# A change to a kernel

A Trainium2 kernel in Tile. Each change is traced through the code before it is run; then its result is given, and at the end why.

## The inputs

From the reference program:

~~~python
D_MODEL = 1024
BATCH = 1
SEQ = 256
DEPTH = 2
HEAD_DIM = 64
ROPE_THETA = 10000.0
NEG_INF = -1e30
BIG_SCORE = 1e30
LN_EPS = 1e-5
Q_BLOCK = 128
A_HEADS = 4
A_VDIM = 2 * HEAD_DIM
B_HEADS = 8
B_KV_HEADS = 2
IDX_HEADS = 4
IDX_DIM = 64
DSA_TOPK = 256
DSA_Q_CHUNK = 64
C_HEADS = 8
MOBA_BLOCK = 256
MOBA_TOPK = 3
MOBA_Q_CHUNK = 16
D_HEADS = 8
D_KV_HEADS = 2
NSA_CMP_LEN = 32
NSA_CMP_STRIDE = 16
NSA_SLC_BLOCK = 64
NSA_SLC_TOPK = 16
NSA_WINDOW = 512
NSA_PHI_HIDDEN = 256
NSA_Q_CHUNK = 32
F_DENSE = 2816
N_EXPERTS = 8
TOP_K = 2
F_EXPERT = 3584
MOE_BLOCK = 256
DN_ALPHA = (2 * DEPTH) ** 0.25
DN_BETA = (8 * DEPTH) ** -0.25
N_EVEN = (DEPTH + 1) // 2
N_ODD = DEPTH // 2
A_QK = A_HEADS * 2 * HEAD_DIM
A_V = A_HEADS * A_VDIM
B_Q = B_HEADS * HEAD_DIM
B_KV = B_KV_HEADS * HEAD_DIM
I_Q = IDX_HEADS * IDX_DIM
EVEN_SIZES = (A_QK, A_QK, A_V, B_Q, B_KV, B_KV, I_Q, IDX_DIM, IDX_HEADS)
P_EVEN = sum(EVEN_SIZES)
D_MIX_EVEN = A_V + B_Q
C_QKV = C_HEADS * HEAD_DIM
def setup_inputs(seed: int = 0) -> dict:
    key = jax.random.key(seed)
    keys = iter(jax.random.split(key, 32))
    def nrm(shape, scale):
        return jax.random.normal(next(keys), shape, F32) * scale
    d = D_MODEL
    return {
        'x': nrm((BATCH, SEQ, d), 1.0),
        'ev_w_in': nrm((N_EVEN, d, P_EVEN), d ** -0.5),
        'ev_w_out': nrm((N_EVEN, D_MIX_EVEN, d), D_MIX_EVEN ** -0.5 * DN_BETA),
        'dif_lambda': nrm((N_EVEN, 4, HEAD_DIM), 0.1),
        'dif_subln': 1.0 + nrm((N_EVEN, A_VDIM), 0.05),
        'ffd_w_gate': nrm((N_EVEN, d, F_DENSE), d ** -0.5),
        'ffd_w_up': nrm((N_EVEN, d, F_DENSE), d ** -0.5),
        'ffd_w_down': nrm((N_EVEN, F_DENSE, d), F_DENSE ** -0.5 * DN_BETA),
        'od_w_in': nrm((N_ODD, d, P_ODD), d ** -0.5),
        'od_w_out': nrm((N_ODD, D_MIX_ODD, d), D_MIX_ODD ** -0.5 * DN_BETA),
        'nsa_gate_b': nrm((N_ODD, D_HEADS * 3), 0.01),
        'nsa_pe': nrm((N_ODD, 2, NSA_CMP_LEN, HEAD_DIM), 0.1),
        'nsa_phi_w1': nrm((N_ODD, 2, NSA_CMP_LEN * HEAD_DIM, NSA_PHI_HIDDEN), (NSA_CMP_LEN * HEAD_DIM) ** -0.5),
        'nsa_phi_w2': nrm((N_ODD, 2, NSA_PHI_HIDDEN, HEAD_DIM), NSA_PHI_HIDDEN ** -0.5),
        'moe_w_router': nrm((N_ODD, d, N_EXPERTS), d ** -0.5),
        'moe_b_router': nrm((N_ODD, N_EXPERTS), 0.01),
        'moe_w_gate': nrm((N_ODD, N_EXPERTS, d, F_EXPERT), d ** -0.5),
        'moe_w_up': nrm((N_ODD, N_EXPERTS, d, F_EXPERT), d ** -0.5),
        'moe_w_down': nrm((N_ODD, N_EXPERTS, F_EXPERT, d), F_EXPERT ** -0.5 * DN_BETA),
        'ln_mix_g': 1.0 + nrm((DEPTH, d), 0.05),
        'ln_mix_b': nrm((DEPTH, d), 0.02),
        'ln_ffn_g': 1.0 + nrm((DEPTH, d), 0.05),
        'ln_ffn_b': nrm((DEPTH, d), 0.02),
    }
def setup_inputs(seed=0):
    import zlib
    import numpy as np
    out = dict(_drawn_inputs(seed))
    spreads = {}
    factors = {'dif_lambda': 8.0,
     'dif_subln': 4.201,
     'nsa_gate_b': 64.0,
     'nsa_pe': 6.195,
     'moe_b_router': 21.673}
    for name, (base, spread) in spreads.items():
        noise = np.random.default_rng([zlib.crc32(name.encode()), seed]).standard_normal(out[name].shape)
        drawn = base * np.exp(spread * noise) if base else spread * noise
        out[name] = jnp.asarray(drawn.astype(out[name].dtype))
    for name, factor in factors.items():
        out[name] = (out[name] * factor).astype(out[name].dtype)
    return out
~~~

## The kernel

This version passes the check below. Parts that the changes do not touch are left out, as marked.

~~~python
import math
from contextlib import ExitStack, contextmanager, nullcontext
import concourse.bass as bass
import concourse.tile as tile
from concourse import mybir
from concourse._compat import with_exitstack
F32 = mybir.dt.float32
F32R = mybir.dt.float32r
BF16 = mybir.dt.bfloat16
U32 = mybir.dt.uint32
I32 = mybir.dt.int32
AF = mybir.ActivationFunctionType
ALU = mybir.AluOpType
AX = mybir.AxisListType
P = 128
S = 256
D = 1024
NT = 2
KD = D // P
NEG = -1e30
GONE = -3e38
F_DENSE = 2816
NE = 8
F_EXP = 3584
EPS = 1e-5
ALPHA = 4 ** 0.25
LAM_INIT = 0.8 - 0.6 * math.exp(0.0)
TOPK = 64
NCMP = 15
TPG = 1
NRAW = 4
NSPLIT = 5
NRAW2 = 21
@with_exitstack
def hybrid_kernel(ctx, tc, x, ev_w_in, ev_w_out, dif_lambda, dif_subln, ffd_w_gate, ffd_w_up, ffd_w_down,
# ... lines 36 to 39 left out
    PSUM = bass.MemoryType.PSUM
    def mkpool(name, bufs=1, side="left", **kw):
        return tc.tile_pool(name=name, bufs=bufs, side=side, reuse_waits="tile", **kw)
    const = ctx.enter_context(mkpool("const"))
    wraw = ctx.enter_context(mkpool("wraw", NRAW))
    act = ctx.enter_context(mkpool("act"))
    wsplit = ctx.enter_context(mkpool("wsplit", NSPLIT))
    fctx = ctx.enter_context(ExitStack())
    split_pools = [wsplit] * NSPLIT
    nsplit = [0]
    NEXTRA = 2 * (8 - NSPLIT)
    @contextmanager
    def products_in_order():
        traced = nc.cur_bb.bb.instructions
        last = traced[-1]
        yield
        start = next(k for k in reversed(range(len(traced))) if traced[k] is last) + 1
        todo = [i for i in traced[start:] if i.engine == mybir.EngineType.PE]
        for a, b in zip(todo, todo[1:]):
            tc.add_manual_dep(b, a.name, mybir.DependencyInfo(mybir.DependencyClass.NoSync,
                                                              mybir.DependencyReason.DATA), reason="in order")
    @contextmanager
    def more_raw(name, n, first=0):
        with mkpool(name, n) as pool:
            raw_pools.append((pool, n))
            nraw[0] = first
            yield
            raw_pools.pop()
            nraw[0] = 0
    @contextmanager
    def more_split(name, side="left", first=0):
        with mkpool(name, 8 - NSPLIT, side) as pool:
            split_pools.extend([pool] * (8 - NSPLIT))
            nsplit[0] = first
            yield
            del split_pools[NSPLIT:]
            nsplit[0] = 0
    lnp = fctx.enter_context(mkpool("lnp"))
    fr = fctx.enter_context(mkpool("fr"))
    raw_pools = [(wraw, NRAW)]
    nraw = [0]
    xt = act.tile([P, NT, D], F32, tag="res", name="x0", bufs=2)
    rt = fr.tile([P, NT, 5, 32], F32, name="rt")
    colrow = const.tile([P, P], F32, name="colrow")
    nc.gpsimd.iota(colrow, pattern=[[1, P]], base=0, channel_multiplier=-1, allow_small_or_imprecise_dtypes=True)
    ident = const.tile([P, P], F32, name="ident")
    nc.vector.tensor_scalar(ident, colrow, 0.0, None, op0=ALU.is_equal)
    identb = const.tile([P, P], BF16, name="identb")
    nc.vector.tensor_copy(identb, ident)
    causalb = const.tile([P, P], BF16, name="causalb")
    nc.vector.tensor_scalar(causalb, colrow, 0.0, NEG, op0=ALU.is_gt, op1=ALU.mult)
    loads = []
    def raw_tile():
        n = nraw[0] % sum(b for _, b in raw_pools)
        nraw[0] += 1
        for pool, b in raw_pools:
            if n < b:
                return pool.tile([P, 1024], F32, tag="raw", name="raw")
            n -= b
    def load_raw(src, kt, n):
        raws = []
        step = max(1, min(kt, 1024 // n))
        for k0 in range(0, kt, step):
            kk = min(step, kt - k0)
            raw = raw_tile()
            rv = raw[:, :kk * n]
            ld = nc.sync.dma_start(rv.rearrange("p (k n) -> p k n", n=n),
                                   src[k0 * P:(k0 + kk) * P, :].rearrange("(k p) n -> p k n", p=P))
            loads.append(ld.ins)
            raws.append((rv, kk, n))
        return raws
    def behind(ins):
        return tc.issue_after(ins) if ins is not None else nullcontext()
    def split_w(raws, after=()):
        ps_ = []
        for i, (rv, kk, n) in enumerate(raws):
# ... lines 116 to 118 left out
            wh = pool.tile([P, 1024], F32R, tag="wh", name="wh")
            wl = pool.tile([P, 1024], F32R, tag="wl", name="wl")
            nc.scalar.copy(wh[:, :w], rv)
            with behind(after[i] if i < len(after) else None):
                nc.vector.tensor_tensor(wl[:, :w], rv, wh[:, :w].bitcast(F32), ALU.subtract)
            for k in range(0, w, n):
                ps_.append((wh[:, k:k + n], wl[:, k:k + n]))
        return ps_
    def load_w(src, kt, n, after=()):
        return split_w(load_raw(src, kt, n), after)
    def mm3(ps, pairs, first=True, last=True):
        n = len(pairs)
        for i, ((ah, al), (wh, wl)) in enumerate(pairs):
            nc.tensor.matmul(ps, ah, wh, start=first and i == 0, stop=False)
            nc.tensor.matmul(ps, ah, wl, start=False, stop=False)
            nc.tensor.matmul(ps, al, wh, start=False, stop=last and i == n - 1)
    lowed = []
    def split_psum(hi, lo, ps, scale=None):
        if scale is None:
            nc.scalar.copy(hi, ps)
            lowed.append(nc.vector.tensor_tensor(lo, ps, hi.bitcast(F32), ALU.subtract).ins)
        else:
            nc.scalar.activation(hi, ps, AF.Copy, scale=scale)
            nc.vector.scalar_tensor_tensor(lo, ps, scale, hi.bitcast(F32), op0=ALU.mult, op1=ALU.subtract)
    def transposed(pool, tag, src, hi, lo, n):
        for i0 in range(0, n, 4):
            m = min(4, n - i0)
            ps = pool.tile([P, 4, P], F32, tag=tag, name="tps")
            for i in range(m):
                nc.tensor.transpose(ps[:, i], src[:, (i0 + i) * P:(i0 + i + 1) * P], ident)
            split_psum(hi[:, i0:i0 + m], lo[:, i0:i0 + m], ps[:, :m])
    def parts_tiles():
        return [(fr.tile([P, KD, P], F32R, tag="xTh", name="xTh", bufs=3),
                 fr.tile([P, KD, P], F32R, tag="xTl", name="xTl", bufs=3)) for _ in range(NT)]
    def parts(tiles, k):
        return tiles[0][:, k], tiles[1][:, k]
    def x_parts(src):
        ts = (fr.tile([P, KD, P], F32R, tag="xTh", name="xTh", bufs=3),
              fr.tile([P, KD, P], F32R, tag="xTl", name="xTl", bufs=3))
        transposed(at, "sp", src, ts[0], ts[1], KD)
        return [parts(ts, k) for k in range(KD)]
    def rsqrt(pool, v, scale, eps, w):
        y = pool.tile([P, w], F32, tag="rsq_y", name="rsq_y", bufs=2)
        q = pool.tile([P, w], F32, tag="rsq_q", name="rsq_q", bufs=2)
        m = pool.tile([P, w], F32, tag="rsq_m", name="rsq_m", bufs=2)
        nc.vector.tensor_scalar(m, v, -0.5 * scale, -0.5 * eps, op0=ALU.mult, op1=ALU.add)
        nc.vector.tensor_scalar(q.bitcast(I32), m.bitcast(I32), 1, 2, op0=ALU.logical_shift_left,
                                op1=ALU.logical_shift_right)
        nc.vector.tensor_scalar(y.bitcast(I32), q.bitcast(I32), -1.0, float(0x5f3759df - 0x00400000),
                                op0=ALU.mult, op1=ALU.add)
        for _ in range(3):
            if w == 1:
                nc.vector.tensor_scalar(q, y, y, m, op0=ALU.mult, op1=ALU.mult)
                nc.vector.tensor_scalar(y, q, 1.5, y, op0=ALU.add, op1=ALU.mult)
            else:
                nc.vector.tensor_tensor(q, y, y, ALU.mult)
                nc.vector.tensor_tensor(q, q, m, ALU.mult)
                nc.vector.scalar_tensor_tensor(y, q, 1.5, y, op0=ALU.add, op1=ALU.mult)
        return y
    def ln_rows(l, i, q=nc.gpsimd, alloc=None):
        g, b = [alloc() if alloc else lnp.tile([P, D], F32, tag=n, name=n) for n in ("lng", "lnb")]
        gv, bv_ = ((ln_mix_g, ln_mix_b), (ln_ffn_g, ln_ffn_b))[i]
        q.dma_start(g, gv[l:l + 1, :].to_broadcast([P, D]))
        q.dma_start(b, bv_[l:l + 1, :].to_broadcast([P, D]))
        return g, b
    def layer_stats(z):
        st = act.tile([P, 2, 6], F32, tag="ln_st", name="ln_st", bufs=2)
        mv = act.tile([P, 2], F32, tag="ln_mv", name="ln_mv", bufs=2)
        for h in range(2):
            nc.vector.bn_stats(st[:, h], z[:, h * 512:(h + 1) * 512])
        nc.vector.bn_aggr(mv, st.rearrange("p a b -> p (a b)"))
        return mv[:, 0:1], rsqrt(act, mv[:, 1:2], 1.0, EPS, 1)
    normed = []
    def normalize(z, mu, r, g, b, y):
        cs = [slice(h * 512, (h + 1) * 512) for h in range(2)]
        for c in cs:
            nc.vector.scalar_tensor_tensor(y[:, c], z[:, c], mu, g[:, c], op0=ALU.subtract, op1=ALU.mult)
        for c in cs:
            last = nc.vector.scalar_tensor_tensor(y[:, c], y[:, c], r, b[:, c], op0=ALU.mult, op1=ALU.add)
        normed.append(last.ins)
    def layer_norm(z, g, b, y=None):
        mu, r = layer_stats(z)
        normalize(z, mu, r, g, b, z if y is None else y)
        return mu, r
    mm = fctx.enter_context(mkpool("mm", 2, space=PSUM))
    at = fctx.enter_context(mkpool("at", 2, space=PSUM))
    TAGS = ("sps", "ips", "hps", "dtps", "x3ps", "lg")
    def bank(shape=(P, 512), name="bk"):
        return at.tile(list(shape), F32, tag="sp" if name in TAGS else "at", name=name)
    def mbank(name, tag="mm"):
        return mm.tile([P, 512], F32, tag=tag, name=name)
# ... lines 210 to 223 left out
    def mixer_out(ws, mp_, res, y, t, order, z=None):
        z = y[:, t] if z is None else z
        ps = [mbank("mops", "mo") for _ in range(2)]
        for i in order:
            for c in range(2):
                mm3(ps[c], [(parts(mp_[t], k), ws[c][k]) for k in range(4 * i, 4 * i + 4)],
                    first=i == order[0], last=i == order[1])
        for c in range(2):
            cs = slice(c * 512, (c + 1) * 512)
            nc.vector.scalar_tensor_tensor(z[:, cs], res[:, t, cs], ALPHA, ps[c], op0=ALU.mult, op1=ALU.add)
        return layer_norm(z, *gb, y[:, t])
    def project(xp, src, n, consume, raws=None, after=()):
        w = split_w(raws or load_raw(src, KD, n), after)
        for t in range(NT):
            ps = mbank("mmps")
            mm3(ps[:, :n], list(zip(xp[t], w)))
            consume(t, ps)
    def rope(pool, ps, nh, t, dst, scaled=False, gqa=False):
# ... lines 242 to 245 left out
        a = pool.tile([P, 8, 2, 32], F32, tag="rope_a", name="rope_a", bufs=2)
        u = pool.tile([P, 8, 2, 32], F32, tag="rope_u", name="rope_u", bufs=2)
# ... lines 248 to 259 left out
    def evac(dst, src):
        flip[0] ^= 1
        if flip[0]:
            nc.scalar.copy(dst, src)
        else:
            nc.vector.tensor_copy(dst, src)
    def to_heads(dst, srcs, t):
        ps = bank((P, 4, P), "hps")
        for i, s in enumerate(srcs):
            nc.tensor.transpose(ps[:, i], s, ident)
        evac(dst[:, :, t * P:(t + 1) * P], ps[:, :len(srcs)])
    def to_blocks(dst, srcs, t):
        ps = bank((P, 4, P), "hps")
        for i, s in enumerate(srcs):
            nc.tensor.transpose(ps[:, i], s, ident)
        for half in range(2):
            r = slice(half * 64, half * 64 + 64)
            evac(dst[r, :, half, t * P:(t + 1) * P], ps[r, :len(srcs)])
    def blocks_tile(pool, n, name):
        b = pool.tile([P, n, 2, S], F32, name=name)
        nc.gpsimd.memset(b[0:64, :, 1], 0.0)
        nc.gpsimd.memset(b[64:128, :, 0], 0.0)
        return b
    def pairs_of(r):
        return [r[:, i * P:(i + 1) * P] for i in range(r.shape[-1] // P)]
    def softmax8(pool, qT, kb_, kslot, qt, maskb, sums):
        nk = (qt + 1) * P
        ns = 512 // (2 * nk)
        nm = pool.tile([P, 8], F32, tag="nm", name="nm", bufs=3)
        e = [pool.tile([P, 4, S], F32, tag="e", name="e", bufs=NE_) for _ in range(2)]
# ... lines 290 to 303 left out
    def scale8(e, f, nk):
        for i in range(8):
            ei = e[i // 4][:, i % 4, :nk]
            nc.vector.tensor_scalar(ei, ei, f[:, i:i + 1], None, op0=ALU.mult)
    def pv_T(pool, oT, e, qt, vsl, shared, first=True, last=True):
        for kb in range(qt + 1):
            for half in range(2):
# ... lines 311 to 313 left out
                pT = pool.tile([P, 4, P], F32, tag="pT", name="pT", bufs=3)
# ... lines 315 to 323 left out
    def weighted(pool, q, kb_, kslot, qt, maskb, gate_=None):
        sums = pool.tile([P, 8], F32, tag="sums", name="sums", bufs=3)
        e = softmax8(pool, q, kb_, kslot, qt, maskb, sums)
        rs = pool.tile([P, 8], F32, tag="rs", name="rs", bufs=3)
        nc.vector.reciprocal(rs, sums)
        if gate_ is not None:
            nc.vector.tensor_tensor(rs.rearrange("p (r g) -> p r g", g=2), rs.rearrange("p (r g) -> p r g", g=2),
                                    gate_, ALU.mult)
        scale8(e, rs, (qt + 1) * P)
        return e
    wr = const.tile([P, KD, NE], F32, name="wr")
    br = const.tile([P, NE], F32, name="br")
# ... lines 336 to 346 left out
    NE_ = 4
    bkB = blocks_tile(ap, 1, "bkB")
    bv = ap.tile([P, NT, P], F32, name="bv")
    iqT = ap.tile([P, 2, S], F32, name="iqT")
    ikB = blocks_tile(ap, 1, "ikB")
    iw = ap.tile([P, NT, 4], F32, name="iw")
    bqT = ap.tile([P, 4, S], F32, name="bqT")
    aqT = ap.tile([P, 4, S], F32, name="aqT")
    akB = blocks_tile(ap, 4, "akB")
    av = ap.tile([P, NT, 512], F32, name="av")
    roped = lambda: ap.tile([P, 512], F32, tag="roped", name="roped", bufs=2)
    def c_b(t, ps):
        r = roped()
        rope(ap, ps[:, 0:128], 2, t, r[:, 0:128])
        rope(ap, ps[:, 256:512], 4, t, r[:, 256:512])
        nc.scalar.copy(bv[:, t], ps[:, 128:256])
        to_blocks(bkB, [r[:, 0:128]], t)
        to_heads(iqT, [r[:, 256:384], r[:, 384:512]], t)
    def c_i(t, ps):
        r = roped()
        rope(ap, ps[:, 0:64], 1, t, r[:, 0:64])
        nc.vector.tensor_copy(r[:, 64:128], r[:, 0:64])
        nc.vector.tensor_copy(iw[:, t], ps[:, 64:68])
        to_blocks(ikB, [r[:, 0:128]], t)
    def c_rope(to, dst, scaled, gqa=False):
        def f(t, ps):
            r = roped()
            rope(ap, ps, 8, t, r, scaled, gqa)
            to(dst, pairs_of(r), t)
        return f
# ... lines 377 to 379 left out
    for qt in range(NT):
        nk = (qt + 1) * P
        rl = ap.tile([P, 4, S], F32, tag="e", name="rl", bufs=NE_)
# ... lines 383 to 389 left out
        sc = ap.tile([P, S], F32, tag="score", name="score", bufs=2)
# ... lines 391 to 395 left out
        m8 = ap.tile([P, 8], F32, tag="m8", name="m8", bufs=2)
        for _ in range(TOPK // 8):
            nc.vector.max(m8, sc[:, :nk])
            nc.vector.match_replace(sc[:, :nk], m8, sc[:, :nk], GONE)
        sb = ap.tile([P, nk], BF16, name=f"selb{qt}")
# ... lines 401 to 403 left out
    def dsa_probs(qt):
        return weighted(ap, bqT, bkB, lambda s: 0, qt, selb[qt])
    def dsa_out(qt, e):
        oT = mbank("oT", "mo").rearrange("p (s q) -> p s q", q=P)
        pv_T(ap, oT, e, qt, lambda g, kb: bv[:, kb, g * 64:g * 64 + 64], True)
        split_psum(mixp[qt][0][:, 4:8], mixp[qt][1][:, 4:8], oT)
    def diff_probs(qt):
        nk = (qt + 1) * P
        sums = ap.tile([P, 8], F32, tag="sums", name="sums", bufs=3)
        e = softmax8(ap, aqT, akB, lambda s: s, qt, causalb, sums)
        rs = ap.tile([P, 8], F32, tag="rs", name="rs", bufs=3)
        nc.vector.reciprocal(rs, sums)
        cf = ap.tile([P, 4], F32, tag="cf", name="cf", bufs=2)
        nc.vector.scalar_tensor_tensor(cf, sums[:, 0::2], nlam, rs[:, 1::2], op0=ALU.mult, op1=ALU.mult)
        w = ap.tile([P, 4, S], F32, tag="dw", name="dw", bufs=2)
# ... lines 419 to 423 left out
    def diff_out(qt, w, rs):
        o = mbank("ops", "mo").rearrange("p (s q) -> p s q", q=P)
        for kb in range(qt + 1):
# ... lines 427 to 429 left out
            pT = ap.tile([P, 4, P], F32, tag="pT", name="pT", bufs=3)
# ... lines 431 to 434 left out
        ms = ap.tile([P, 4], F32, tag="ms", name="ms", bufs=2)
        sq = ap.tile([P, 4, P], F32, tag="rope_a", name="sq", bufs=2)
# ... lines 437 to 439 left out
        rq = ap.tile([P, 4], F32, tag="rq", name="rq", bufs=2)
# ... lines 441 to 444 left out
        on = ap.tile([P, 4, P], F32, tag="rope_u", name="on", bufs=2)
# ... lines 446 to 450 left out
    x1 = act.tile([P, NT, D], F32, tag="res", name="x1", bufs=2)
# ... lines 452 to 455 left out
    lam4 = ap.tile([P, 4, 64], F32, name="lam4")
    subln = ap.tile([P, 1], F32, name="subln")
# ... lines 458 to 460 left out
    lamp = ap.tile([P, 2, 64], F32, name="lamp")
    nc.vector.tensor_tensor(lamp, lam4[:, 0::2], lam4[:, 1::2], ALU.mult)
    lams = ap.tile([P, 2], F32, name="lams")
    nc.vector.tensor_reduce(lams, lamp, axis=AX.X, op=ALU.add)
    nc.scalar.activation(lams, lams, AF.Exp)
    nlam = ap.tile([P, 1], F32, name="nlam")
# ... lines 467 to 487 left out
    x2 = act.tile([P, NT, D], F32, tag="res", name="x2", bufs=2)
    with more_split("splitf", "right", NSPLIT), mkpool("ffn") as fp, more_raw("rawf", NEXTRA):
        g, b = gb
        KF = F_DENSE // P
        x1p.append(x_parts(x1[:, 1]))
        hT = [(fp.tile([P, KF, P], F32R, name=f"hTh{t}"), fp.tile([P, KF, P], F32R, name=f"hTl{t}"))
              for t in range(NT)]
        for c0 in range(0, F_DENSE, 512):
# ... lines 496 to 499 left out
            for t in range(NT):
# ... lines 501 to 504 left out
                h = fp.tile([P, 512], F32, tag="h", name="h", bufs=2)
# ... lines 506 to 539 left out
    NE_ = 4
    w1 = od_w_in[0]
    dqT = lp.tile([P, 4, S], F32, tag="e", name="dqT", bufs=NE_)
    drT = ap.tile([P, 4, S], F32, name="drT")
    cqT = lp.tile([P, 4, S], F32, name="cqT")
    cv = lp.tile([P, NT, 512], F32, name="cv")
    ksB = blocks_tile(ap, 1, "ksB")
    kwB = blocks_tile(ap, 1, "kwB")
    kvc = ap.tile([P, NT, S], F32, name="kvc")
    vsw = ap.tile([P, NT, 2, P], F32, name="vsw")
    gate = ap.tile([P, NT, 24], F32, name="gate")
    ckB = blocks_tile(lp, 4, "ckB")
    gateb = ap.tile([P, 24], F32, name="gateb")
    nc.gpsimd.dma_start(gateb, nsa_gate_b[0:1].to_broadcast([P, 24]))
    pe32 = ap.tile([32, P], F32, name="pe32")
    nc.gpsimd.dma_start(pe32, nsa_pe[0].rearrange("z (j a) d -> (z j) (a d)", a=2))
    w2 = ap.tile([P, 2, 2, 64], F32, name="w2")
    for z in range(2):
        nc.gpsimd.dma_start(w2[:, z], nsa_phi_w2[0, z].rearrange("(m p) d -> p m d", p=P))
    def c_dq(t, ps):
        raw = roped()
        nc.scalar.activation(raw.rearrange("p (r g d) -> p g r d", g=2, r=4),
                             ps.rearrange("p (g r d) -> p g r d", g=2, r=4), AF.Copy, scale=0.125)
        r = roped()
        rope(ap, ps, 8, t, r, True, True)
        to_heads(dqT, pairs_of(raw), t)
        to_heads(drT, pairs_of(r), t)
    def c_kv(t, ps):
        nc.scalar.copy(kvc[:, t], ps[:, 0:256])
        nc.scalar.copy(vsw[:, t, 0], ps[:, 384:512])
        r = roped()
        rope(ap, ps[:, 256:384], 2, t, r[:, 0:128])
        to_blocks(ksB, [r[:, 0:128]], t)
    def c_w(t, ps):
        nc.scalar.copy(vsw[:, t, 1], ps[:, 128:256])
        r = roped()
        rope(ap, ps[:, 0:128], 2, t, r[:, 0:128])
        to_blocks(kwB, [r[:, 0:128]], t)
        g = gate[:, t]
        nc.vector.tensor_tensor(g, ps[:, 256:280], gateb, ALU.add)
        nc.vector.tensor_scalar(g, g, -80.0, None, op0=ALU.max)
        nc.scalar.activation(g, g, AF.Exp, scale=-1.0)
        nc.vector.tensor_scalar(g, g, 1.0, None, op0=ALU.add)
        nc.vector.reciprocal(g, g)
    selm = ap.tile([P, NT, 64], F32, name="selm")
    with tc.issue_after(turned):
# ... lines 586 to 589 left out
        peT = ap.tile([P, 32], F32, name="peT")
        nc.vector.tensor_copy(peT, pet)
        kcB = ap.tile([P, 2, 16], F32, name="kcB")
        nc.vector.memset(kcB, 0.0)
        vblk = ap.tile([P, 2, 4, 64], F32, name="vblk")
        bmask = ap.tile([P, 4], F32, name="bmask")
# ... lines 596 to 598 left out
        fold = ap.tile([P, 30], F32, name="fold")
# ... lines 600 to 603 left out
    def compress():
# ... lines 605 to 612 left out
        km = ap.tile([P, 2, 2, P], F32, tag="rope_u", name="km", bufs=2)
        nc.scalar.copy(km, kp)
        xr = lp.tile([P, 2, 16, 32], F32, tag="e", name="xr", bufs=NE_)
# ... lines 616 to 632 left out
        hs = ap.tile([P, 2, S], F32, tag="rope_u", name="cmp_hs", bufs=2)
# ... lines 634 to 637 left out
        hb_ = ap.tile([P, 4, 30], F32, tag="cmp_h", name="cmp_h", bufs=1)
        nc.vector.tensor_copy(hb_, ht[:, :, :30])
        u = ap.tile([P, 4, 30], F32, tag="cmp_u", name="cmp_u", bufs=1)
# ... lines 641 to 644 left out
        nc.scalar.activation(u, u, AF.Exp, scale=-2.0 * math.sqrt(2.0 / math.pi))
# ... lines 646 to 648 left out
        gr = lp.tile([P, 2, 2, 4, 32], F32, tag="e", name="gr", bufs=NE_)
# ... lines 650 to 668 left out
    cval = ap.tile([P, NT, NCMP], F32, name="cval")
    cneg = ap.tile([P, NT, NCMP], F32, name="cneg")
# ... lines 671 to 675 left out
    def gates(qt, br):
        return gate[:, qt].rearrange("p (g r b) -> p r g b", g=2, b=3)[:, :, :, br]
    def compressed():
# ... lines 679 to 683 left out
        ec = ap.tile([P, NT, 2, 4, 32], F32, name="ec")
# ... lines 685 to 689 left out
        mx = ap.tile([P, NT, 8], F32, name="mx")
# ... lines 691 to 700 left out
    def nsa_start(qt):
        oT = mbank("oT", "mo").rearrange("p (s q) -> p s q", q=P)
        for i, kb_ in ((0, ksB), (1, kwB)):
            e = weighted(lp, drT, kb_, lambda s: 0, qt, causalb, gates(qt, 1 + i))
            pv_T(lp, oT, e, qt, gv(i), True, first=i == 0, last=False)
        return oT
    def nsa_end(qt, oT):
        pcT = bank((P, 2, P), "pcT")
        for g in range(2):
            nc.tensor.transpose(pcT[:, g], ec[:, qt, g].rearrange("p a n -> p (a n)"), ident)
        pc = ap.tile([P, 2, P], F32, tag="pc", name="pc", bufs=1)
        evac(pc, pcT)
        for s_ in range(4):
            for g in range(2):
                nc.tensor.matmul(oT[g * 64:g * 64 + 64, s_], vblk[:, g, s_], pc[:, g],
                                 start=False, stop=True, skip_group_check=True)
        split_psum(mixp[qt][0][:, 4:8], mixp[qt][1][:, 4:8], oT)
    def moba(qt):
        e = weighted(lp, cqT, ckB, lambda s: s, qt, causalb)
        oT = mbank("oT", "mo").rearrange("p (s q) -> p s q", q=P)
        pv_T(lp, oT, e, qt, lambda h, kb: cv[:, kb, h * 64:h * 64 + 64], False)
        split_psum(mixp[qt][0][:, 0:4], mixp[qt][1][:, 0:4], oT)
    x3 = act.tile([P, NT, D], F32, tag="res", name="x3", bufs=2)
    iota8 = act.tile([P, NE], F32, name="iota8")
    nc.gpsimd.iota(iota8, pattern=[[1, NE]], base=0, channel_multiplier=0, allow_small_or_imprecise_dtypes=True)
    assign = act.tile([P, NT, NE], BF16, name="assign")
    weight = act.tile([P, NT, NE], F32, name="weight")
    posm = act.tile([P, NT, NE], F32, name="posm")
    before = act.tile([P, P], BF16, name="before")
    nc.vector.tensor_scalar(before, colrow, 0.0, None, op0=ALU.is_gt)
    ones = act.tile([P, P], BF16, name="ones")
    nc.vector.memset(ones, 1.0)
    gwr = act.tile([P, KD, NE], F32, name="gwr")
    s1 = act.tile([P, NE], F32, name="s1")
    s0 = act.tile([P, NE], F32, name="s0")
    def router_weights():
        ps = bank((P, 2, NE), "rsps")
        for i, row in enumerate(gb):
            for k0 in range(0, KD, 4):
# ... lines 740 to 742 left out
                rT = lp.tile([P, 4, P], F32, tag="pT", name="rowT", bufs=3)
# ... lines 744 to 751 left out
    def router(t, z, mu, r, xT):
# ... lines 753 to 760 left out
        L = act.tile([P, NE], F32, tag="L", name="L", bufs=2)
        mr = act.tile([P, 1], F32, tag="ln_mr", name="ln_mr", bufs=2)
        nc.vector.scalar_tensor_tensor(mr, mu, -1.0, r, op0=ALU.mult, op1=ALU.mult)
        nc.vector.scalar_tensor_tensor(L, s1, mr, s0, op0=ALU.mult, op1=ALU.add)
        nc.vector.scalar_tensor_tensor(L, lg, r, L, op0=ALU.mult, op1=ALU.add)
        m8 = act.tile([P, 8], F32, tag="rm8", name="rm8", bufs=2)
        i8 = act.tile([P, 8], U32, tag="ri8", name="ri8", bufs=2)
        nc.vector.max(m8, L)
        nc.vector.max_index(i8, m8, L)
        idx = act.tile([P, 2], F32, tag="ridx", name="ridx", bufs=2)
        nc.vector.tensor_copy(idx, i8[:, 0:2])
        o1 = act.tile([P, 2, NE], F32, tag="ro", name="ro", bufs=2)
# ... lines 773 to 779 left out
        w = act.tile([P, 2], F32, tag="rw", name="rw", bufs=2)
# ... lines 781 to 803 left out
    zs = [fr.tile([P, D], F32, tag=tag, name="z", bufs=3) for tag in ("xTh", "xTl")]
# ... lines 805 to 809 left out
    router(0, zs[0], *mu_r, lp.tile([P, KD, P], F32, tag="e", name="zT", bufs=NE_))
# ... lines 811 to 817 left out
    gu = ctx.enter_context(mkpool("gu", 4, space=PSUM))
    yp = ctx.enter_context(mkpool("yp", 2, space=PSUM))
    tr = ctx.enter_context(mkpool("tr", 2, space=PSUM))
    mp = ctx.enter_context(mkpool("moe"))
    def trb(shape, name):
        return tr.tile(list(shape), F32, tag="tr", name=name)
    rbank = trb
    iota = mp.tile([P, P], F32, name="iota")
    nc.gpsimd.iota(iota, pattern=[[1, P]], base=0, channel_multiplier=0, allow_small_or_imprecise_dtypes=True)
    xh = act.tile([P, NT, D], F32R, tag="res", name="x3h", bufs=2)
    xl = mp.tile([P, NT, D], F32R, name="x3l")
    total = router(1, zs[1], *mu_r, mp.tile([P, KD, P], F32, tag="xeh", name="zT", bufs=2))
    for t in range(NT):
        nc.tensor.matmul(total, ones, assign[:, t], start=t == 0, stop=t == NT - 1)
    NS = NE - 1
    key = mp.tile([P, NE], F32, name="key")
    nc.vector.scalar_tensor_tensor(key, total, 8.0, iota8, op0=ALU.mult, op1=ALU.add)
    onehot = mp.tile([P, NS, NS], F32, name="onehot")
    rank = mp.tile([P, NS], F32, name="rank")
# ... lines 837 to 841 left out
    def by_rank(name, src, n):
        tmp = mp.tile([P, NT, NS, NS], F32, tag="bytmp", name="bytmp", bufs=1)
        dst = mp.tile([P, n, NS], F32, name=name)
        nc.vector.tensor_tensor(tmp[:, :n], src[:, :, None, :].to_broadcast([P, n, NS, NS]),
                                onehot[:, None].to_broadcast([P, n, NS, NS]), ALU.mult)
        nc.vector.tensor_reduce(dst, tmp[:, :n], axis=AX.X, op=ALU.add)
        return dst
# ... lines 849 to 852 left out
    idxi = mp.tile([P, NS], I32, name="idxi")
    nc.vector.tensor_copy(idxi, idxr[:, 0])
    SMALL = 64
    ORDER = (None, 0, 3, 1, 4, 2, 5, 6)
    FEW = (None, 3, 4, 5, 6)
    MORE = [(r, SMALL if r in FEW else P) for r in ORDER] + [(None, SMALL + P)]
    over = mp.tile([P, len(MORE) + 1], F32, name="over")
    for i, (r, base) in enumerate(MORE):
        nc.vector.tensor_scalar(over[:, i + 1:i + 2], total[:, 0:1] if r is None else countr[:, 0, r:r + 1],
                                float(-base), 0.0, op0=ALU.add, op1=ALU.max)
    nc.vector.tensor_reduce(over[:, 0:1], over[:, 1:], axis=AX.X, op=ALU.max)
    overi = mp.tile([P, len(MORE) + 1], I32, name="overi")
    nc.vector.tensor_scalar(overi, over, 0.49, None, op0=ALU.add)
    acc = x3
    def columns(r):
        return (posm[:, :, 0:1], weight[:, :, 0:1]) if r is None else (posr[:, :, r:r + 1], weightr[:, :, r:r + 1])
    def dispatch(rs):
        n = len(rs)
        d = mp.tile([P, NT, 2, P], F32R, tag="d", name="d", bufs=1)
        for t in range(NT):
            for i, (r, base) in enumerate(rs):
                nc.vector.tensor_scalar(d[:, t, i], iota, float(base - 4096), columns(r)[0][:, t],
                                        op0=ALU.add, op1=ALU.is_equal)
        xe = []
        for src, nm in ((xh, "xeh"), (xl, "xel")):
            dst = [mp.tile([P, KD, P], F32R, tag=nm, name=nm, bufs=2) for _ in range(n)]
            for k0 in range(0, KD, 2):
                ps = trb((P, 2, n, P), "xeps")
                for k in range(2):
                    for t in range(NT):
                        nc.tensor.matmul(ps[:, k], src[:, t, (k0 + k) * P:(k0 + k + 1) * P], d[:, t, :n],
                                         start=t == 0, stop=t == NT - 1)
                for i in range(n):
                    evac(dst[i][:, k0:k0 + 2], ps[:, :, i])
            xe.append(dst)
        ps = trb((P, 4, P), "dps")
        for i in range(n):
            for t in range(NT):
                nc.tensor.transpose(ps[:, 2 * i + t], d[:, t, i].bitcast(F32), ident)
        gp = trb((P, 2), "gp")
        for i, (r, base) in enumerate(rs):
            for t in range(NT):
                nc.tensor.matmul(gp[:, i:i + 1], d[:, t, i].bitcast(F32), columns(r)[1][:, t],
                                 start=t == 0, stop=t == NT - 1)
        gs = mp.tile([P, 2], F32, tag="gs", name="gs", bufs=3)
        nc.vector.tensor_copy(gs[:, :n], gp[:, :n])
        res = {}
        for i, r in enumerate(rs):
            dT = mp.tile([P, NT, P], F32R, tag="dT", name="dT", bufs=4)
            evac(dT, ps[:, 2 * i:2 * i + 2])
            res[r] = ([(xe[0][i][:, k], xe[1][i][:, k]) for k in range(KD)], gs[:, i:i + 1], dT)
        return res
    def dispatch_small(r, first):
        d = mp.tile([P, NT, P], F32 if first else F32R, tag="d", name="d_s", bufs=1)
        for t in range(NT):
            for h in range(2):
                last = nc.vector.tensor_scalar(d[:, t, h * SMALL:(h + 1) * SMALL], iota[:, 0:SMALL], -4096.0,
                                               columns(r)[0][:, t], op0=ALU.add, op1=ALU.is_equal)
        marks["d"] = last.ins
        xs = mp.tile([P, KD, SMALL], F32, tag="xs", name="xs", bufs=2)
        srcs = (x3,) if first else (xh, xl)
        for k0 in range(0, KD, 4):
            ps = trb((P, 4, SMALL), "xeps")
            for k in range(4):
                for t in range(NT):
                    for j, src in enumerate(srcs):
                        nc.tensor.matmul(ps[:, k], src[:, t, (k0 + k) * P:(k0 + k + 1) * P], d[:, t, 0:SMALL],
                                         start=t == 0 and j == 0, stop=t == NT - 1 and j == len(srcs) - 1)
            evac(xs[:, k0:k0 + 4], ps)
        gp = trb((P, 1), "gp")
        for t in range(NT):
            nc.tensor.matmul(gp, d[:, t].bitcast(F32), columns(r)[1][:, t], start=t == 0, stop=t == NT - 1)
        gs = mp.tile([P, 2], F32, tag="gs", name="gs", bufs=3)
        nc.vector.tensor_copy(gs[:, 0:1], gp)
        ps = trb((P, NT, P), "dps")
        for t in range(NT):
            nc.tensor.transpose(ps[:, t], d[:, t].bitcast(F32), ident)
        dT = mp.tile([P, NT, P], F32R, tag="dT", name="dT", bufs=4)
        evac(dT, ps)
        return {(r, 0): (xs, gs[:, 0:1], dT)}
    CHUNKS = [(c, min(1024, F_EXP - c)) for c in range(0, F_EXP, 1024)]
    def weights_of(e):
        ws = (moe_w_gate, moe_w_up, moe_w_down)
        if isinstance(e, int):
            return [w[0, e] for w in ws]
        return [w[0, bass.ds(e, 1)].rearrange("o d f -> (o d) f") for w in ws]
    def halves(w, n):
        return [w[:, j:j + 512] for j in range(0, n, 512)]
    def whole(raws):
        return [rv[:, k:k + n] for rv, kk, n in raws for k in range(0, kk * n, n)]
    def hbuf(name):
        return mp.tile([P, 512], F32, tag="h", name=name, bufs=2)
    def gate_up(ws, c0, n, xe, mid):
        raws = [load_raw(w[:, c0:c0 + n], KD, n) for w in ws[:2]]
        banks = []
        for i, nm in enumerate(("pg", "pu")):
            ps = [gu.tile([P, 512], F32, tag="gu", name=nm) for _ in range(n // 512)]
# ... lines 950 to 965 left out
    def gate_up_small(ws, c0, n, xs, mid):
        step = max(1, 1024 // n)
        ps = [gu.tile([P, 512], F32, tag="gu", name="pgu") for _ in range(n // 512)]
# ... lines 969 to 985 left out
    def turn(hs):
        ts = []
        for h in hs:
            hh = mp.tile([P, 4, P], F32R, tag="hTh", name="hTh", bufs=2)
            hl = mp.tile([P, 4, P], F32R, tag="hTl", name="hTl", bufs=2)
            transposed(tr, "tr", h, hh, hl, 4)
            ts += [(hh[:, k], hl[:, k]) for k in range(4)]
        return ts
    def turn_small(hs):
        ts = []
        for h in hs:
            ps = trb((P, 4, SMALL), "tps")
            for k in range(4):
                nc.tensor.transpose(ps[:, k], h[:SMALL, k * P:(k + 1) * P], ident[:SMALL, :SMALL])
            hT = mp.tile([P, 4, SMALL], F32, tag="hTh", name="hT_s", bufs=2)
            evac(hT, ps)
            ts += [hT[:, k] for k in range(4)]
        return ts
    def down(ws, c0, n, ts, ys):
        raws = load_raw(ws[2][c0:c0 + n, :], n // P, D)
        for k, raw in enumerate(raws):
            (wh, wl), = split_w([raw])
            for y, h_, l_ in zip(ys, halves(wh, D), halves(wl, D)):
                mm3(y, [(ts[k], (h_, l_))], first=c0 == 0 and k == 0, last=c0 + n == F_EXP and k == n // P - 1)
    def down_small(ws, c0, n, ts, ys):
        wd = whole(load_raw(ws[2][c0:c0 + n, :], n // P, D))
        for k, w in enumerate(wd):
            for i in range(2):
                nc.tensor.matmul(ys[0][i * SMALL:(i + 1) * SMALL], ts[k], w[:, i * 512:(i + 1) * 512],
                                 start=c0 == 0 and k == 0, stop=c0 + n == F_EXP and k == n // P - 1)
    def split_y(y, gs):
        yh = mp.tile([P, 512], F32R, tag="hTh", name="yh", bufs=2)
        yl = mp.tile([P, 512], F32R, tag="hTl", name="yl", bufs=2)
        nc.scalar.activation(yh, y, AF.Copy, scale=gs)
        nc.vector.scalar_tensor_tensor(yl, y, gs, yh.bitcast(F32), op0=ALU.mult, op1=ALU.subtract)
        return yh, yl
    def combine(ys, gs, dT, first):
        for c in range(2):
            cs = slice(c * 512, (c + 1) * 512)
            rows = slice(0, P)
            if len(ys) == 2:
                yh, yl = split_y(ys[c], gs)
            else:
                rows = slice(c * SMALL, (c + 1) * SMALL)
                if c == 0:
                    yh, yl = split_y(ys[0], gs)
            for t in range(NT):
                ps = trb((P, 512), "cps")
                nc.tensor.matmul(ps, dT[rows, t], yh[rows], start=True, stop=False)
                nc.tensor.matmul(ps, dT[rows, t], yl[rows], start=False, stop=True)
                if first:
                    nc.vector.scalar_tensor_tensor(acc[:, t, cs], x3[:, t, cs], ALPHA, ps, op0=ALU.mult, op1=ALU.add)
                else:
                    nc.vector.tensor_tensor(acc[:, t, cs], acc[:, t, cs], ps, ALU.add)
    def experts(runs, groups, small, disp):
        turns, pend = [], []
        def mid():
            while turns:
                turns.pop(0)()
        for p, (r, base) in enumerate(runs):
            e = 0 if r is None else nc.values_load(idxi[0:1, r:r + 1], engines=(mybir.EngineType.SP,),
                                                   min_val=1, max_val=NE - 1)
            ws = weights_of(e)
            sm = r in small
            xe, gs, dT = disp.pop((r, base))
            ys = [yp.tile([P, 512], F32, tag="y", name="y") for _ in range(1 if sm else 2)]
            for i, (c0, n) in enumerate(CHUNKS):
                hs = (gate_up_small if sm else gate_up)(ws, c0, n, xe, mid)
                for f in pend:
                    f()
                ts = []
                turns.append(lambda ts=ts, hs=hs, sm=sm: ts.extend((turn_small if sm else turn)(hs)))
                pend = [lambda ws=ws, c0=c0, n=n, ts=ts, ys=ys, sm=sm: (down_small if sm else down)(ws, c0, n, ts, ys)]
                if i == 1:
                    for q in groups.get(p, ()):
                        if runs[q[0]][0] in small:
                            disp.update(dispatch_small(runs[q[0]][0], False))
                        else:
                            disp.update(dispatch([runs[n_] for n_ in q]))
            pend.append(lambda ys=ys, gs=gs, dT=dT, p=p: turns.append(
                lambda: combine(ys, gs, dT, p == 0 and bool(small))))
        mid()
        for f in pend:
            f()
        mid()
    disp = dispatch_small(None, True)
    for t in range(NT):
        with tc.issue_after(marks["zT"]):
            nc.scalar.copy(xh[:, t], x3[:, t])
        with tc.issue_after(marks["d"]):
            nc.vector.tensor_tensor(xl[:, t], x3[:, t], xh[:, t].bitcast(F32), ALU.subtract)
    with products_in_order():
        experts([(r, 0) for r in ORDER], {0: ((1, 3),), 1: ((2,),), 3: ((4,),), 4: ((5,),), 5: ((6,),), 6: ((7,),)}, FEW, disp)
    def tokens_over(i):
        return nc.values_load(overi[0:1, i:i + 1], min_val=0, max_val=S)
    with tc.If(tokens_over(0) > 0):
        for i, run in enumerate(MORE):
            with tc.If(tokens_over(i + 1) > 0):
                experts([run], {}, (), dispatch([run]))
    g, b = ln_rows(1, 1, nc.sync, raw_tile)
    for t in (1, 0):
        z = acc[:, t]
        mu, r = layer_stats(z)
        cs = [slice(h * 512, (h + 1) * 512) for h in range(2)]
        if t == 0:
            normalize(z, mu, r, g, b, z)
        else:
            mr = act.tile([P, 1], F32, tag="ln_mr", name="ln_mr", bufs=2)
            nc.vector.scalar_tensor_tensor(mr, mu, -1.0, r, op0=ALU.mult, op1=ALU.mult)
            for c, eng in zip(cs, (nc.gpsimd, nc.vector)):
                nc.scalar.activation(z[:, c], z[:, c], AF.Identity, bias=mr, scale=r)
                eng.tensor_tensor(z[:, c], z[:, c], g[:, c], ALU.mult)
                eng.tensor_tensor(z[:, c], z[:, c], b[:, c], ALU.add)
        for c in cs:
            nc.sync.dma_start(out[0, t * P:(t + 1) * P, c], z[:, c])
_INS = ['x', 'ev_w_in', 'ev_w_out', 'dif_lambda', 'dif_subln', 'ffd_w_gate', 'ffd_w_up', 'ffd_w_down',
# ... lines 1102 to 1104 left out
_OUTS = [((1, S, D), 'float32')]
def _rope_table():
    import numpy as np
    inv = np.float32(10000.0) ** (-np.arange(0, 64, 2, dtype=np.float32) / np.float32(64))
    ang = np.arange(S, dtype=np.float32)[:, None] * inv[None, :].astype(np.float32)
    c, s = np.cos(ang).astype(np.float32), np.sin(ang).astype(np.float32)
    f = np.float32(0.125)
    return np.ascontiguousarray(np.stack([c, s, -s, c * f, s * f], axis=1))
def kernel(**inputs):
# ... lines 1114 to 1117 left out
    from concourse.bass_utils import run_bass_kernel_spmd as _run
    nc = _bacc.Bacc("TRN2", target_bir_lowering=False, num_devices=1)
    arrays, args = {}, []
    for name in _INS + ['rope_table']:
        a = _rope_table() if name == 'rope_table' else _np.ascontiguousarray(inputs[name])
        arrays[f"in_{name}_dram"] = a
        args.append(nc.dram_tensor(f"in_{name}_dram", a.shape, _mybir.dt.from_np(a.dtype), kind="ExternalInput").ap())
    for i, (shape, dtype) in enumerate(_OUTS):
        dt = _mybir.dt.from_np(_np.dtype(dtype))
        args.append(nc.dram_tensor(f"out_{i}_dram", shape, dt, kind="ExternalOutput").ap())
    with _tile.TileContext(nc, schedule_with_timeline_sim=True) as tc:
        hybrid_kernel(tc, *args)
    r = _run(nc, [arrays], core_ids=[0])
    return r.results[0]["out_0_dram"]
~~~

## The check

Each version is built for the chip and then run in the instruction-level simulator with its race detector on. The run must end, and the outputs must be finite and agree with the reference within bounds. A version can fail by a data race, a semaphore race, a deadlock, NaN or inf, wrong values, a read of memory that it has not written, or a refusal by the build. The simulator fills memory that was never written with NaN and refuses most reads of bytes that still belong to an earlier tile. Tile gives a tile its slot at its first write; tiles of one tag take their slots in the order in which the code first writes them, while other ready work may be reordered; a deadlock over slots is found when the kernel is built.

## Change 1, to the kernel above

~~~diff
--- before.py
+++ after.py
@@ -80,13 +80,13 @@
     nraw = [0]
     xt = act.tile([P, NT, D], F32, tag="res", name="x0", bufs=2)
     rt = fr.tile([P, NT, 5, 32], F32, name="rt")
-    colrow = const.tile([P, P], F32, name="colrow")
+    colrow = fr.tile([P, P], F32, name="colrow")
     nc.gpsimd.iota(colrow, pattern=[[1, P]], base=0, channel_multiplier=-1, allow_small_or_imprecise_dtypes=True)
     ident = const.tile([P, P], F32, name="ident")
     nc.vector.tensor_scalar(ident, colrow, 0.0, None, op0=ALU.is_equal)
-    identb = const.tile([P, P], BF16, name="identb")
+    identb = fr.tile([P, P], BF16, name="identb")
     nc.vector.tensor_copy(identb, ident)
-    causalb = const.tile([P, P], BF16, name="causalb")
+    causalb = fr.tile([P, P], BF16, name="causalb")
     nc.vector.tensor_scalar(causalb, colrow, 0.0, NEG, op0=ALU.is_gt, op1=ALU.mult)
     loads = []
     def raw_tile():
@@ -864,6 +864,8 @@
     overi = mp.tile([P, len(MORE) + 1], I32, name="overi")
     nc.vector.tensor_scalar(overi, over, 0.49, None, op0=ALU.add)
     acc = x3
+    identr = mp.tile([P, P], F32R, name="identr")
+    nc.vector.tensor_copy(identr, ident)
     def columns(r):
         return (posm[:, :, 0:1], weight[:, :, 0:1]) if r is None else (posr[:, :, r:r + 1], weightr[:, :, r:r + 1])
     def dispatch(rs):
@@ -1037,7 +1039,26 @@
                     nc.vector.scalar_tensor_tensor(acc[:, t, cs], x3[:, t, cs], ALPHA, ps, op0=ALU.mult, op1=ALU.add)
                 else:
                     nc.vector.tensor_tensor(acc[:, t, cs], acc[:, t, cs], ps, ALU.add)
-    def experts(runs, groups, small, disp):
+    def residual():
+        zs = []
+        for t in range(NT):
+            ah = wsplit.tile([P, D], F32R, tag="wh", name="ah")
+            al = wsplit.tile([P, D], F32R, tag="wl", name="al")
+            nc.scalar.copy(ah, acc[:, t])
+            nc.vector.tensor_tensor(al, acc[:, t], ah.bitcast(F32), ALU.subtract)
+            zs.append([gu.tile([P, 512], F32, tag="gu", name="zps") for _ in range(2)])
+            for part in (ah, al):
+                for c in range(2):
+                    nc.tensor.matmul(zs[t][c], identr, part[:, c * 512:(c + 1) * 512], start=part is ah, stop=False)
+        return zs
+    def combine_last(zs, ys, gs, dT):
+        yh, yl = split_y(ys[0], gs)
+        for part in (yh, yl):
+            for t in (1, 0):
+                for c in range(2):
+                    rows = slice(c * SMALL, (c + 1) * SMALL)
+                    nc.tensor.matmul(zs[t][c], dT[rows, t], part[rows], start=False, stop=part is yl)
+    def experts(runs, groups, small, disp, last=False):
         turns, pend = [], []
         def mid():
             while turns:
@@ -1058,46 +1079,64 @@
                 pend = [lambda ws=ws, c0=c0, n=n, ts=ts, ys=ys, sm=sm: (down_small if sm else down)(ws, c0, n, ts, ys)]
                 if i == 1:
                     for q in groups.get(p, ()):
-                        if runs[q[0]][0] in small:
-                            disp.update(dispatch_small(runs[q[0]][0], False))
+                        if q[0][0] in small:
+                            disp.update(dispatch_small(q[0][0], False))
                         else:
-                            disp.update(dispatch([runs[n_] for n_ in q]))
-            pend.append(lambda ys=ys, gs=gs, dT=dT, p=p: turns.append(
-                lambda: combine(ys, gs, dT, p == 0 and bool(small))))
+                            disp.update(dispatch(q))
+            if not last:
+                pend.append(lambda ys=ys, gs=gs, dT=dT, r=r: turns.append(
+                    lambda: combine(ys, gs, dT, r is None and bool(small))))
         mid()
+        zs = residual() if last else None
         for f in pend:
             f()
         mid()
+        if last:
+            combine_last(zs, ys, gs, dT)
+        return zs
     disp = dispatch_small(None, True)
     for t in range(NT):
         with tc.issue_after(marks["zT"]):
             nc.scalar.copy(xh[:, t], x3[:, t])
         with tc.issue_after(marks["d"]):
             nc.vector.tensor_tensor(xl[:, t], x3[:, t], xh[:, t].bitcast(F32), ALU.subtract)
+    runs = [(r, 0) for r in ORDER]
     with products_in_order():
-        experts([(r, 0) for r in ORDER], {0: ((1, 3),), 1: ((2,),), 3: ((4,),), 4: ((5,),), 5: ((6,),), 6: ((7,),)}, FEW, disp)
+        experts(runs[:-1], {0: ((runs[1], runs[3]),), 1: (runs[2:3],), 3: (runs[4:5],), 4: (runs[5:6],), 5: (runs[6:7],)}, FEW,
+                disp)
     def tokens_over(i):
         return nc.values_load(overi[0:1, i:i + 1], min_val=0, max_val=S)
     with tc.If(tokens_over(0) > 0):
         for i, run in enumerate(MORE):
             with tc.If(tokens_over(i + 1) > 0):
                 experts([run], {}, (), dispatch([run]))
+    with products_in_order():
+        zs = experts(runs[-1:], {}, FEW, dispatch_small(ORDER[-1], False), True)
     g, b = ln_rows(1, 1, nc.sync, raw_tile)
+    st = mp.tile([P, NT, 2, 6], F32, name="last_st")
+    mv = mp.tile([P, NT, 2], F32, name="last_mv")
     for t in (1, 0):
-        z = acc[:, t]
-        mu, r = layer_stats(z)
-        cs = [slice(h * 512, (h + 1) * 512) for h in range(2)]
-        if t == 0:
-            normalize(z, mu, r, g, b, z)
-        else:
-            mr = act.tile([P, 1], F32, tag="ln_mr", name="ln_mr", bufs=2)
-            nc.vector.scalar_tensor_tensor(mr, mu, -1.0, r, op0=ALU.mult, op1=ALU.mult)
-            for c, eng in zip(cs, (nc.gpsimd, nc.vector)):
-                nc.scalar.activation(z[:, c], z[:, c], AF.Identity, bias=mr, scale=r)
-                eng.tensor_tensor(z[:, c], z[:, c], g[:, c], ALU.mult)
-                eng.tensor_tensor(z[:, c], z[:, c], b[:, c], ALU.add)
-        for c in cs:
-            nc.sync.dma_start(out[0, t * P:(t + 1) * P, c], z[:, c])
+        for c in range(2):
+            nc.vector.bn_stats(st[:, t, c], zs[t][c])
+        nc.vector.bn_aggr(mv[:, t], st[:, t].rearrange("p a b -> p (a b)"))
+    r = rsqrt(mp, mv[:, :, 1], 1.0, EPS, NT)
+    mr = mp.tile([P, 1], F32, name="last_mr")
+    nc.vector.scalar_tensor_tensor(mr, mv[:, 1, 0:1], -1.0, r[:, 1:2], op0=ALU.mult, op1=ALU.mult)
+    cs = [slice(c * 512, (c + 1) * 512) for c in range(2)]
+    for c in range(2):
+        nc.scalar.activation(acc[:, 1, cs[c]], zs[1][c], AF.Identity, bias=mr, scale=r[:, 1:2])
+    for c in range(2):
+        nc.vector.scalar_tensor_tensor(acc[:, 0, cs[c]], zs[0][c], mv[:, 0, 0:1], g[:, cs[c]],
+                                       op0=ALU.subtract, op1=ALU.mult)
+    for c in range(2):
+        z = acc[:, 1, cs[c]]
+        nc.vector.tensor_tensor(z, z, g[:, cs[c]], ALU.mult)
+        nc.vector.tensor_tensor(z, z, b[:, cs[c]], ALU.add)
+        nc.sync.dma_start(out[0, P:2 * P, cs[c]], z)
+    for c in range(2):
+        z = acc[:, 0, cs[c]]
+        nc.vector.scalar_tensor_tensor(z, z, r[:, 0:1], b[:, cs[c]], op0=ALU.mult, op1=ALU.add)
+        nc.sync.dma_start(out[0, 0:P, cs[c]], z)
 _INS = ['x', 'ev_w_in', 'ev_w_out', 'dif_lambda', 'dif_subln', 'ffd_w_gate', 'ffd_w_up', 'ffd_w_down',
         'od_w_in', 'od_w_out', 'nsa_gate_b', 'nsa_pe', 'nsa_phi_w1', 'nsa_phi_w2',
         'moe_w_router', 'moe_b_router', 'moe_w_gate', 'moe_w_up', 'moe_w_down',
~~~

### Trace

1. The diff, hunk by hunk.
 - Constants: `colrow` (512 B per partition), `identb` and `causalb` (256 B each) move from `const` to `fr`.
 - `identr`: a new F32R [P, P] tile in `mp`, written by VectorE from `ident`.
 - `residual`: tags `wh`/`wl` of `wsplit`, four `gu` banks named `zps`, F32R matmuls with `identr`.
 - `combine_last`: `split_y` tiles, `dT`, and accumulation into those four banks.
 - `experts`: `groups` now holds run tuples; the combine flag is `r is None`; `last` skips `combine` and adds `residual` and `combine_last`.
 - Driver: seven runs, then the overflow `If`s, then the eighth run in a second `products_in_order`.
 - Tail: statistics and normalization read PSUM directly; new `mp` tiles `last_st`, `last_mv`, `last_mr` and the `rsq_*` tags; two output stores per row tile.

2. Moved constants. Does a read come after `fr` is gone? `fr` was entered on `fctx`, as were `mm` and `at`. The expert part opens 4 + 2 + 2 PSUM banks, so `fctx` must end before that. The printed reads of `colrow` are `ident`, `causalb` and `before = act.tile(...)`, all earlier. `causalb` is read by `diff_probs`, `nsa_start` and `moba`, also earlier. No printed expert line names `identb`; `turn_small`, `transposed` and `dispatch` use `ident`, which stays in `const`. `router` is partly left out and its second call comes late; the printed lines give it `before` and `ones` in `act`. No printed line reads a freed constant.

3. Space. While `fr` lives, the 1024 B merely change pool. Afterwards 1024 B are free. Additions in `mp`, with 32 B padding: `identr` 512, `last_st` 2*2*6*4 = 96, `last_mv` 32, `last_mr` 32, three `rsq` tags with two buffers 192. The sum is 864 B, below 1024. `ah`, `al` and the `split_y` tiles use existing tags of equal size: 1024 words in `wh`/`wl`, 512 in `hTh`/`hTl`. Space does not grow.

4. `groups` by hand. `runs` is (None,0), (0,0), (3,0), (1,0), (4,0), (2,0), (5,0), (6,0).
 - p=0: q = ((0,0),(1,0)); `q[0][0]` is 0, not in `FEW`, so `dispatch(q)` makes both entries.
 - p=1: q = [(3,0)], small. p=3: [(4,0)], small. p=4: [(2,0)], wide. p=5: [(5,0)], small.
 - p=6 runs (5,0) and dispatches nothing. The last call gets `dispatch_small(6, False)`, keyed (6,0).
 Each `disp.pop((r, base))` finds its key: p=2 needs (3,0) from p=1, p=3 needs (1,0) from p=0.

5. The combine flag. On the first run r is None and `small` is `FEW`, so `acc` gets `ALPHA * x3 + ps`. Inside the `If`s `small` is `()`, so even r=None adds. The overflow experts now add to `acc` before the last run, and `residual` reads `acc` after them in program order. Since `MORE` includes (6,64), that excess is still counted. Addition order alone changes.

6. Last-run control flow. `CHUNKS` start at 0, 1024, 2048, 3072. After the loop `turns` holds the fourth chunk's turn and `pend` its `down_small`. `mid()` fills `ts`; `residual()` is traced; `f()` runs the down product; `combine_last` follows. `down_small` sets `stop` at `c0 + n == F_EXP`, so `ys[0]` is complete before `split_y`. With r=6 in `FEW` there is one `ys` tile, which `combine_last` expects.

7. Slots. Can four `zps` banks starve another tile? `gu` has 4 buffers. Every `gu` tile of the last run belongs to `gate_up_small`, all traced before `residual`; its body is partly left out, but its results `hs` are already transposed by `mid()`. Afterwards the down product uses `yp` and `combine_last` allocates no PSUM. No later `gu` request exists, so holding four banks to the end waits on nobody. `wh`/`wl` need two of five slots, and small experts' printed down path makes no splits. The forced PE order puts `residual` before the last down product; its inputs depend on `acc`, not on that product. No cycle.

8. PSUM accumulation. For each (t, c), `ah` has start=True over 128 partitions and 512 columns, then `al`, then `yh[rows]`, then `yl[rows]` with stop=True. The Trainium skill's PSUM page says the first flag clears bits over the whole bank and later matmuls add where the bit is set. Each bank holds one group, so no other start clears it. For c=1 the operands sit on partitions 64 to 127 and the earlier writes used all rows. Could different row tiles overlap in one bank? The later pair needs `yh`, which needs the completed down product, issued after `residual` on PE. The Trainium skill's TensorE page says matmuls complete in program order, so the residual writes have ended.

9. Values. `dispatch_small` writes the assignment twice, in columns 0:64 and 64:128, so `dT[rows]` and `gs` fit either half. `y` holds output columns 0:512 on partitions 0:64 and 512:1024 on 64:128; slice c goes to `zs[t][c]`. `ah + al` carries `acc` to two F32R parts and the identity is exact in F32R. `identr` is F32R like its moving operand.

10. Tail. `rsqrt` with w=2 reads `mv[:, :, 1]`, [P, 2] at step 2. The branch gives q = y*y*m, then (q + 1.5)*y with m = -0.5*(v + eps): the same iteration. `mr` is -mean times r for row tile 1. Row 1 becomes z*r + mr, then g, then b. Row 0 is (z - mean)*g, then *r + b. Each VectorE instruction has at most one tensor input in PSUM: `zs[0][c]` with `g` in SBUF. ScalarE reads PSUM with [P, 1] bias and scale. GpSimd is not used on these tiles. `acc` is overwritten only after `residual` copied it, an edge Tile tracks.

11. The second `products_in_order`. It evaluates `last = traced[-1]` on `nc.cur_bb.bb.instructions` immediately after the outer `If`. Could the list be empty, so that the build stops on an index error? The kernel emits nothing between the `If` and this line; whether leaving an `If` leaves an instruction in the current block is the builder's affair and no printed line settles it. The danger stays open. If the list is not empty, the identity search finds `last` and edges join PE instructions of one block, in trace order.

12. Names and loads after the `If`. Outer `zs` is rebound only after `router(1, zs[1], ...)` ran. `r` and `mr` are rebound after all deferred calls, which bind their values as defaults. `values_load` for r=6 is new after the `If`s, but runs inside them in the same form. `ln_rows` takes two raw slots after the last weights, and nothing asks for raw tiles later.

13. Weighing. No printed line gives a race, a slot cycle, an unwritten read or a wrong sum. The riskiest new access is the late accumulation into `zs[t][c]`, closed by the single start in `residual` and the lack of later `gu` tiles. The remaining risk is `traced[-1]` on a block just begun, then an unseen late use of a moved constant. The forecast is a pass.

Verdict before the run: it passes the check (chance of passing: 69 in 100).

### Result

The version passed the check.

## Why change 1 passed

A near version deadlocked:

~~~text
DeadlockException: Deadlock detected!
Tile gs_10219 (needed by I-10144, BassTileConditionalBlock from kernel.py::1109) is waiting for a slot of tag 'gs' (without tag= or offset=, a tile's tag is its name) of pool 'moe' (bufs=3); only 1 of that tag's slots is held (by gs_9880), but this control-flow block can't start until as many are free as its body uses.
If the tiles on a line above must be live at the same time, raise bufs= for their tag or give some of them another tag.
  line 1167, in kernel: with _tile.TileContext(nc, schedule_with_timeline_sim=True) as tc:
~~~

From that version to this one:

~~~diff
--- before.py
+++ after.py
@@ -1103,6 +1103,6 @@
     runs = [(r, 0) for r in ORDER]
     with products_in_order():
-        experts(runs[:-1], {0: ((runs[1], runs[3]),), 1: (runs[2:3],), 3: (runs[4:5],), 4: (runs[5:6],), 5: (runs[6:7],),
-                            6: (runs[7:],)}, FEW, disp)
+        experts(runs[:-1], {0: ((runs[1], runs[3]),), 1: (runs[2:3],), 3: (runs[4:5],), 4: (runs[5:6],), 5: (runs[6:7],)}, FEW,
+                disp)
     def tokens_over(i):
         return nc.values_load(overi[0:1, i:i + 1], min_val=0, max_val=S)
@@ -1112,5 +1112,5 @@
                 experts([run], {}, (), dispatch([run]))
     with products_in_order():
-        zs = experts(runs[-1:], {}, FEW, disp, True)
+        zs = experts(runs[-1:], {}, FEW, dispatch_small(ORDER[-1], False), True)
     g, b = ln_rows(1, 1, nc.sync, raw_tile)
     st = mp.tile([P, NT, 2, 6], F32, name="last_st")
~~~

The overflow `tc.If` blocks were the place where this could most easily have broken. Each `dispatch([run])` in their bodies requests tag `gs`, declared with `bufs=3`, and nine runs stand in `MORE`. The message states the builder's rule for this block: it cannot start until as many of the tag's slots are free as its body uses, here all three.

The near version listed `6: (runs[7:],)`, so `dispatch_small` for the last expert ran inside the first `experts` call. Its `gs`, likely `gs_9880`, stayed live across the blocks, because `combine_last` reads it only after them. Its slot could not be released until the conditional had finished, and the conditional waited for that slot.

The passing version drops that group entry and calls `experts(runs[-1:], {}, FEW, dispatch_small(ORDER[-1], False), True)` after the blocks. The last expert's `gs`, `dT` and `xs` are therefore first written after the conditional; the seven earlier runs have traced their `combine` calls before it. `residual` likewise takes its `gu` banks after the blocks. The message names only `gs`; whether `dT` would have blocked too is not run.

On a chip. No chip run of this version is shown, and a pass in the simulator leaves that open.

The trace in hindsight. Step 4 records the deciding line, "The last call gets `dispatch_small(6, False)`", but draws no conclusion from its place after the `If`s. Step 7 asks about slots only for `gu`, `wh` and `wl`, and never about a `gs` or `dT` live across the conditional; step 13 names the accumulation in `zs` as the riskiest access. The real danger was thus avoided by the code without being tested. The byte sum of 864 against 1024 and the group keys recount correctly. Step 2 leans partly on the omitted body of `router` and step 7 on that of `gate_up_small`. The pass settles step 11's doubt: `traced[-1]` did not stop the build.

To carry over. When a change moves work to after a Tile conditional, list every tile written before it and read after it but not in its body, and check that each such tag still leaves as many free slots as the conditional's body uses.
